# A change to a kernel

A Trainium2 kernel in Tile. Each change is traced through the code before it is run; then its result is given, and at the end why.

## The inputs

From the reference program:

~~~python
D_MODEL = 1024
BATCH = 1
SEQ = 256
DEPTH = 2
PLE_DIM = 256
N_EVEN = (DEPTH + 1) // 2
N_ODD = DEPTH // 2
DA_HEADS = 4
DA_HEAD_DIM = 64
DA_V_DIM = 2 * DA_HEAD_DIM
DA_QK_WIDTH = DA_HEADS * 2 * DA_HEAD_DIM
DA_WIDTH = DA_HEADS * DA_V_DIM
HG_HEADS = 4
HG_KDIM = 128
HG_VDIM = 128
HG_KWIDTH = HG_HEADS * HG_KDIM
HG_WIDTH = HG_HEADS * HG_VDIM
HG_CHUNK = 64
DL_HEADS = 16
DL_HEAD_DIM = D_MODEL // DL_HEADS
DL_PAIRS = ((128, 1), (512, 4), (2048, 16))
FFN_DIM = 4 * D_MODEL
ROPE_THETA = 500000.0
ROT_DIM = 64 // 4
ALPHA = (2 * DEPTH) ** 0.25
BETA = (8 * DEPTH) ** -0.25
LN_EPS = 1e-5
Q_BLOCK = 128
GRID_W = 64
CTX_LEN = 256
HEAD_DIM = 64
GLA_HEADS = 4
NA_HEADS = 6
SWA_HEADS = 6
SWA_KV_HEADS = 2
GLA_W = GLA_HEADS * HEAD_DIM
NA_W = NA_HEADS * HEAD_DIM
SWA_W = SWA_HEADS * HEAD_DIM
SWA_KV_W = SWA_KV_HEADS * HEAD_DIM
MIX_WIDTH = GLA_W + NA_W + SWA_W
GLA_RANK = 16
GLA_TAU = 16.0
GLA_CHUNK = 64
NA_KH = 8
NA_KW = 16
NA_QW = 16
NA_CB = NA_KW + NA_QW
def setup_inputs(seed=0):
    out = dict(first_inputs(seed))
    for name, value in second_inputs(seed + 1).items():
        if name != "x":
            out[name + "_2"] = value
    return out
def setup_inputs(seed=0):
    import zlib
    import numpy as np
    out = dict(_drawn_inputs(seed))
    spreads = {}
    factors = {'da_lambda': 8.0,
     'da_subln_g': 8.0,
     'hg_lb_logits': 8.0,
     'hg_norm_g': 8.0,
     'ple_norm_g': 4.135,
     'norm_mix_2': 4.272,
     'norm_ffn_2': 3.006,
     'gla_wa2_f_2': 2.898,
     'gla_norm_2': 8.0,
     'na_rpb_2': 8.0,
     'swa_sink_2': 8.0}
    for name, (base, spread) in spreads.items():
        noise = np.random.default_rng([zlib.crc32(name.encode()), seed]).standard_normal(out[name].shape)
        drawn = base * np.exp(spread * noise) if base else spread * noise
        out[name] = jnp.asarray(drawn.astype(out[name].dtype))
    for name, factor in factors.items():
        out[name] = (out[name] * factor).astype(out[name].dtype)
    return out
~~~

## The kernel

This version passes the check below. Parts that the changes do not touch are left out, as marked.

~~~python
import math
from contextlib import ExitStack
import numpy as np
import concourse.bass as bass
import concourse.tile as tile
from concourse import mybir
from concourse._compat import with_exitstack
F32 = mybir.dt.float32
F32R = mybir.dt.float32r
U32 = mybir.dt.uint32
AF = mybir.ActivationFunctionType
ALU = mybir.AluOpType
AX = mybir.AxisListType
P = 128
D = 1024
KD = 8
ALPHA = 4.0 ** 0.25
NEG = -1.0e30
DFF = 2816
MARK = lambda lab: None
CST = {}
_off = 0
# ... lines 23 to 29 left out
CST_W = _off
# ... lines 31 to 33 left out
    def put(name, a):
        o, w = CST[name]
        c[:, o:o + w] = a
# ... lines 37 to 58 left out
    def two(a):
        return a.reshape(2, P, -1).transpose(1, 0, 2).reshape(P, -1)
# ... lines 61 to 75 left out
def body(ctx: ExitStack, tc: tile.TileContext, A: dict, out: bass.AP):
    nc = tc.nc
    sb = ctx.enter_context(tc.tile_pool(name="sb", bufs=1))
    psp = ctx.enter_context(tc.tile_pool(name="psp", bufs=1, space=bass.MemoryType.PSUM))
    cnt = [0]
    def T(shape, dt, tag, bufs=1):
        cnt[0] += 1
        return sb.tile(list(shape), dt, name=f"{tag}_{cnt[0]}", tag=tag, bufs=bufs)
    PB = {"acc": 4, "sc": 2, "sm": 1, "fil": 1}
    def PT(tag, shape=(P, 512)):
        cnt[0] += 1
        return psp.tile(list(shape), F32, name=f"{tag}_{cnt[0]}", tag=tag, bufs=PB[tag])
    NT2 = 11
    NA4 = 6
    NX = 3
    NC4 = 3
    def t2(shape, dt=F32):
        return T(shape, dt, "t2", NT2)
    def a4(shape, dt=F32):
        return T(shape, dt, "a4", NA4)
    def c4(shape, dt=F32):
        return T(shape, dt, "c4", NC4)
    mm = nc.tensor.matmul
    V = nc.vector
    S = nc.scalar
    cst = T([P, CST_W], F32, "cst")
    nc.sync.dma_start(cst, A["cst"])
    def C(name):
        o, w = CST[name]
        return cst[:, o:o + w]
    ident = C("ident")
    msk = C("gU").rearrange("p (d n) -> p d n", d=2).bitcast(U32)
    sel = C("sel")
    mhalf = T([P, 4], F32, "mhalf")
    V.memset(mhalf, -0.5)
    def tr(o, i):
        n = i.shape[0]
        nc.tensor.transpose(o, i, ident[:n, :n])
    x = [T([P, D], F32, "x", NX) for _ in range(2)]
    for t in range(2):
        nc.sync.dma_start(x[t], A["x"][0, t * P:(t + 1) * P, :])
    prow = T([96, P], F32, "t2", NT2)
    PRM = ("ln1_g", "ln1_b", "ln2_g", "ln2_b", "norm_mix_2", "norm_ffn_2")
    for i, n in enumerate(PRM):
        nc.sync.dma_start(prow[16 * i:16 * (i + 1), :], A[n].rearrange("l (k p) -> (l k) p", p=P))
    crow = T([16, P], F32, "t2", NT2)
    nc.sync.dma_start(crow[0:8, :], A["c_2"].rearrange("o (k p) -> (o k) p", p=P))
    nc.sync.dma_start(crow[8:16, :], A["c_ctx_2"].rearrange("(k p) -> k p", p=P))
    pt = PT("sm")
    tr(pt[:, 0:96], prow)
    tr(pt[:, 96:112], crow)
    prm = T([P, 6, 2, KD], F32, "prm")
    V.tensor_copy(prm.rearrange("p a l k -> p (a l k)"), pt[:, 0:96])
    cT = T([P, KD, 32], F32, "cT")
    V.memset(cT, 0.0)
    S.activation(cT[:, :, 0:2].rearrange("p k s -> p s k"), pt[:, 96:112].rearrange("p (s k) -> p s k", s=2), AF.Silu)
    def PR(name, l):
        return prm[:, PRM.index(name), l, :]
    class WeightStream:
        NRAW, NSPLIT, AHEAD = 3, 4, 3
        def __init__(self, units):
            self.units, self.used, self.made, self.tiles = units, 0, 0, {}
        def emit(self):
            w, k0, kc, c0, n = self.units[self.made]
            raw = T([P, kc, n], F32, "wr", self.NRAW)
            nc.sync.dma_start(raw, w[k0 * P:(k0 + kc) * P, c0:c0 + n].rearrange("(k p) n -> p k n", p=P))
            hi = T([P, kc, n], F32R, "wh", self.NSPLIT)
            S.copy(hi, raw)
            lo = T([P, kc, n], F32R, "wl", self.NSPLIT)
            V.tensor_tensor(lo, raw, hi, ALU.subtract)
            self.tiles[self.made] = (hi, lo)
            self.made += 1
        def get(self):
            while self.made <= min(self.used + self.AHEAD, len(self.units) - 1):
                self.emit()
            self.used += 1
            return self.tiles.pop(self.used - 1)
    def run(program):
        ws = WeightStream([u for units, _ in program for u in units])
        for units, fn in program:
            fn(*[ws.get() for _ in units])
    def do(fn, *args):
        return ((), lambda: fn(*args))
    def weave(a, b, ahead=False):
        out, j = [], 0
        for i, it in enumerate(a):
            if not ahead:
                out.append(it)
            while j < len(b) and (j + 1) * len(a) <= (i + 1) * len(b):
                out.append(b[j])
                j += 1
            if ahead:
                out.append(it)
        return out + b[j:]
    wcache = {}
    def wk(name, l):
        if (name, l) not in wcache:
            wcache[name, l] = A[name][l]
        return wcache[name, l]
    def proj(w, kdim, chunks, xs, evac, t_outer=(), tag="acc"):
        items = []
        def mms(o, x, wt, u):
            (xh, xl, t), (wh, wl) = x, wt
            for kk in range(2):
                k = 2 * u + kk
                mm(o, xh[:, k, t, :], wh[:, kk, :], start=(k == 0), stop=False)
                mm(o, xh[:, k, t, :], wl[:, kk, :], start=False, stop=False)
                mm(o, xl[:, k, t, :], wh[:, kk, :], start=False, stop=(k == kdim - 1))
        nu = kdim // 2
        for ci, (c0, n) in enumerate(chunks):
            units = [(w, 2 * u, 2, c0, n) for u in range(nu)]
            if ci in t_outer:
                def whole(*wts, ci=ci, n=n):
                    for i, x in enumerate(xs()):
                        ps = PT(tag)[:, 0:n]
                        for u in range(nu):
                            mms(ps, x, wts[u], u)
                        evac(ci, i, ps)
                items.append((units, whole))
            else:
                held = []
                for u in range(nu):
                    def part(wt, ci=ci, n=n, u=u, held=held):
                        x = xs()
                        if u == 0:
                            held.extend(PT(tag)[:, 0:n] for _ in x)
                        for i in range(len(x)):
                            mms(held[i], x[i], wt, u)
                        if u == nu - 1:
                            for i in range(len(x)):
                                evac(ci, i, held[i])
                    items.append(([units[u]], part))
        return items
    def split_evac(hi, lo, ps, scale=None):
        S.copy(hi, ps)
        V.tensor_tensor(lo, ps, hi, ALU.subtract)
# ... lines 212 to 228 left out
    def rsqrt_eps(ms, n, eps, tag="st"):
        v = T([P, n], F32, tag + "a", 4)
        V.tensor_scalar(v, ms, eps, None, ALU.add)
        r = T([P, n], F32, tag + "b", 4)
        nc.gpsimd.tensor_tensor(r, v, mhalf[:, 0:n], ALU.pow)
        return r
    def layer_norm(s, g, b, xT, t):
        st = T([P, 2, 6], F32, "bn", 2)
        for hf in range(2):
# ... lines 238 to 246 left out
    def rms_full(xt, n, tag, eps=1e-6):
        ms = T([P, 1], F32, tag + "ms", 2)
        S.activation(n, xt, AF.Square, scale=1.0 / 32.0, accum_out=ms)
        r = rsqrt_eps(ms, 1, eps, tag + "st")
        V.tensor_scalar(n, xt, r, None, ALU.mult)
    def head_rms(ps, nh, hd, eps, tag):
        ms = T([P, nh], F32, tag + "ms", 2)
        junk = t2([P, nh * hd])
        for h in range(nh):
            S.activation(junk[:, h * hd:(h + 1) * hd], ps[:, h, :], AF.Square, scale=1.0 / math.sqrt(hd),
                         accum_out=ms[:, h:h + 1])
        return rsqrt_eps(ms, nh, eps, tag + "st")
    def masked(ps3, d):
        a = t2([P, 4, P])
        nc.gpsimd.memset(a, 0.0)
        V.copy_predicated(a, msk[:, d:d + 1, :].to_broadcast([P, 4, P]), ps3)
        return a
    OUTC = [(0, 512), (512, 512)]
    def new_xT(tag="x"):
        return (T([P, KD, 2, P], F32R, tag + "h"), T([P, KD, 2, P], F32R, tag + "l"))
    def tiles_of(box):
        return lambda: [(box["T"][0], box["T"][1], t) for t in range(2)]
    class Rot:
        def __init__(self, *tags):
            self.tags, self.i = tags, 0
        def __call__(self, shape=(P, 512)):
            self.i += 1
            return PT(self.tags[(self.i - 1) % len(self.tags)], shape)
    def q4(ps):
        return ps.rearrange("p (k n) -> p k n", k=4)
# ... lines 277 to 287 left out
    def qkT_evac(ps, dst, t, scale, n):
        tl = t2([P, n // 64, 64])
        fl = tl.rearrange("p a b -> p (a b)")
        S.copy(fl, ps)
        rope1(tl, t, n // 64)
        pt = PT("sm")
        p3 = pt[:, 0:n].rearrange("p (k n) -> p k n", n=P)
        for j in range(n // P):
            tr(p3[:, j, :], fl[:, j * P:(j + 1) * P])
        S.activation(dst[:, :, t * P:(t + 1) * P], p3, AF.Copy, scale=scale)
    def softmax_pair(ps, mask, nk):
        s = t2([P, 2, 256])
        mx = T([P, 2], F32, "mx", 4)
        sm = T([P, 2], F32, "sm_", 4)
# ... lines 302 to 308 left out
        return s, r
    def pipeline(steps, first, second):
        got = {}
        def at(i):
            if i < len(steps):
                got[i] = first(*steps[i])
            if i > 0:
                second(*steps[i - 1], *got.pop(i - 1))
        return [do(at, i) for i in range(len(steps) + 1)]
    def even_mixer(xs, y):
# ... lines 319 to 352 left out
        def evac_hf(ci, t, ps):
            sg = t2([P, 512])
            S.activation(sg, ps, AF.Sigmoid)
            V.tensor_tensor(sg, sg, st["oml"], ALU.mult)
            V.tensor_tensor(sg, sg, st["lb"], ALU.add)
            V.tensor_scalar(st["kk"][:, t, :], sg, -1.0, 1.0, ALU.mult, ALU.add)
            S.activation(st["lf"][:, t, :], sg, AF.Ln)
        def evac_hq(ci, t, ps):
            S.activation(st["qq"][:, t, :], ps, AF.Silu)
# ... lines 362 to 393 left out
        def hg1c(t):
            e1, e2, e3, e4, dec = hgq[t]
            p3 = q4(rot())
            for h in range(4):
                mm(p3[:, h, :], e2[:, h, :], e1[:, h, :], start=True, stop=True)
            hgq[t] = (e3, e4.rearrange("p h n -> p (h n)"), dec, masked(p3, 0))
        def evac_hi(ci, t, ps):
            if t == 0:
                st["vv"] = a4([P, 2, 512])
            S.copy(st["vv"][:, t, :], ps)
        def hg2(t):
# ... lines 405 to 430 left out
            hgo[t] = oo
        def out_norm(o3, t, gain, blk):
            r = head_rms(o3, 4, P, 1e-5, "h4")
            yy = t2([P, 4, P])
# ... lines 435 to 441 left out
        def evac_hg(ci, t, ps):
            gg = t2([P, 4, P])
            S.activation(gg.rearrange("p h n -> p (h n)"), ps, AF.Silu)
            V.tensor_tensor(gg, gg, st["hgg"].unsqueeze(1).to_broadcast([P, 4, P]), ALU.mult)
            out_norm(hgo[t], t, gg, 4)
        def evac_q(ci, t, ps):
            if t == 0:
                st["q"] = a4([P, 4, 256])
            qkT_evac(ps, st["q"], t, 0.125, 512)
        def evac_k(ci, t, ps):
            if t == 0:
                st["k"] = a4([P, 4, 256])
            qkT_evac(ps, st["k"], t, 1.0, 512)
        def evac_v(ci, t, ps):
            if t == 0:
                st["v"] = a4([P, 2, 512])
            S.copy(st["v"][:, t, :], ps)
# ... lines 459 to 469 left out
        def da2(h, t, s):
            if h == 0:
                aTs[t] = a4([P, 4, P * (t + 1)])
            pt = PT("sm")
            for j in range(t + 1):
                tr(pt[:, j * P:(j + 1) * P], s[:, 0, j * P:(j + 1) * P])
            V.tensor_copy(aTs[t][:, h, :], pt[:, 0:P * (t + 1)])
        def da_out(t):
            va = st["v"]
            o3 = q4(PT("acc"))
            for h in range(4):
                for j in range(t + 1):
                    mm(o3[:, h, :], aTs[t][:, h, j * P:(j + 1) * P], va[:, j, h * P:(h + 1) * P],
                       start=(j == 0), stop=(j == t))
            out_norm(o3, t, st["subg"].unsqueeze(1).to_broadcast([P, 4, P]), 0)
        def chunk(i, ev, t_outer=()):
            return proj(w, 8, [(512 * i, 512)], xs, ev, t_outer)
        da = pipeline([(h, t) for t in range(2) for h in range(4)], da1, da2)
# ... lines 488 to 493 left out
    def odd_mixer(xs, y):
        w = wk("od_w_in", 0)
        st = {}
        def setup():
            y["T"] = new_xT("m")
        def evac(kind, half, j0, n):
            def f(ci, t, ps):
                key = kind, half
                if t == 0 and j0 == 0:
                    st[key] = a4([P, 2, 512] if kind == "v" else [P, 4, 256])
                if kind == "v":
                    S.copy(st[key][:, t, j0 * P:j0 * P + n], ps)
                else:
                    qkT_evac(ps, st[key][:, j0:j0 + n // P], t, 0.125 if kind == "q" else 1.0, n)
            return f
        def one(half, hp, t):
            q, k = st["q", half], st["k", half]
            nk = P * (t + 1)
            ps = [PT("sc") for _ in range(2)]
            for c in range(2):
                r = slice(64 * c, 64 * c + 64)
                mm(ps[c][:, 0:nk], q[r, hp, t * P:(t + 1) * P], k[r, hp, 0:nk], start=True, stop=True)
            s, rr = softmax_pair(ps, C("odd")[:, 256 - nk:256], nk)
            for c in range(2):
                V.tensor_scalar(s[:, c, 0:nk], s[:, c, 0:nk], rr[:, c:c + 1], None, ALU.mult)
            return (s,)
        def two(half, hp, t, s):
            v = st["v", half]
            nk = P * (t + 1)
            pt = PT("sm")
            p4 = pt[:, 0:2 * nk].rearrange("p (c j n) -> p c j n", c=2, n=P)
            for c in range(2):
                for j in range(t + 1):
                    tr(p4[:, c, j, :], s[:, c, j * P:(j + 1) * P])
            pT = t2([P, 2, t + 1, P])
            if t == 0:
                V.tensor_copy(pT, p4)
            else:
                S.copy(pT, p4)
            o = PT("acc")
            for j in range(t + 1):
                for c in range(2):
# ... lines 536 to 539 left out
        def group(half, j0, n, t_outer=()):
            out = []
            for i, kind in enumerate("qkv"):
                out += proj(w, 8, [(1024 * i + 512 * half + j0 * P, n)], xs, evac(kind, half, j0, n), t_outer if i == 0 else ())
            return out
        def steps(half, hps):
            return pipeline([(half, hp, t) for hp in hps for t in range(2)], one, two)
        return (
            [do(setup)] + group(0, 0, 512, (0,)) + weave(group(1, 0, 256), steps(0, range(4)))
            + weave(group(1, 2, 256), steps(1, range(2))) + steps(1, range(2, 4))
        )
    def bcast_row(row):
        b = T([P, D], F32, "bc", 2)
        nc.sync.dma_start(b, row.partition_broadcast(P))
        return b
    def block1_layer(l, xT, done, side_mix, side_ffn):
        y, xT2, xT3, st = {}, {}, {}, {}
        mixer = even_mixer if l == 0 else odd_mixer
        def ln_rows(n):
            st["g"], st["b"] = bcast_row(A[n + "_g"][l]), bcast_row(A[n + "_b"][l])
        def evac_out(ci, t, ps):
            cs = slice(ci * 512, (ci + 1) * 512)
            if ci == 0 and t == 0:
                xT2["T"] = new_xT()
            V.scalar_tensor_tensor(x[t][:, cs], x[t][:, cs], ALPHA, ps, ALU.mult, ALU.add)
            if ci == 1:
                layer_norm(x[t], st["g"], st["b"], xT2["T"], t)
        out = proj(wk("ev_w_out" if l == 0 else "od_w_out", 0), 8, OUTC, tiles_of(y), evac_out, (1,))
        w1, w2 = wk("ffn_w1", l), wk("ffn_w2", l)
        hid, acc, pss = {}, {}, {}
        NG = 8
        def up_part(g, u, wt):
            wh, wl = wt
            if u == 0:
                pss[g] = [PT("sc", (P, 2, 256)) for _ in range(2)]
            for b in range(4):
                o = pss[g][b // 2][:, b % 2, :]
                for kk in range(2):
                    k = 2 * u + kk
                    bs = slice(b * P, (b + 1) * P)
                    mh, ml = [m[:, k, :, :].rearrange("p t n -> p (t n)") for m in xT2["T"]]
                    mm(o, wh[:, kk, bs], mh, start=(k == 0 and b % 2 == 0), stop=False, skip_group_check=True)
                    mm(o, wh[:, kk, bs], ml, start=False, stop=False, skip_group_check=True)
                    mm(o, wl[:, kk, bs], mh, start=False, stop=(k == 7), skip_group_check=True)
            if u == 3:
                hh, hl = a4([P, 4, 256], F32R), a4([P, 4, 256], F32R)
                for i, ps in enumerate(pss.pop(g)):
                    r = t2([P, 2, 256])
                    S.activation(r, ps, AF.Relu)
                    S.activation(r, r, AF.Square)
                    S.copy(hh[:, 2 * i:2 * i + 2, :], r)
                    V.tensor_tensor(hl[:, 2 * i:2 * i + 2, :], r, hh[:, 2 * i:2 * i + 2, :], ALU.subtract)
                hid[g] = (hh, hl)
        def down_part(g, h, *us):
            hh, hl = hid[g]
            if h == 0:
                acc[g] = [[PT("acc") for _ in range(2)] for _ in range(2)]
            for t in range(2):
                ts_ = slice(t * P, (t + 1) * P)
                for n in range(2):
                    wh, wl = us[n]
                    o = acc[g][t][n]
                    for kk in range(2):
                        b = 2 * h + kk
                        mm(o, hh[:, b, ts_], wh[:, kk, :], start=(b == 0), stop=False)
                        mm(o, hh[:, b, ts_], wl[:, kk, :], start=False, stop=False)
                        mm(o, hl[:, b, ts_], wh[:, kk, :], start=False, stop=(b == 3))
                    if h == 1:
                        cs = slice(n * 512, (n + 1) * 512)
                        if g == 0:
                            V.scalar_tensor_tensor(x[t][:, cs], x[t][:, cs], ALPHA, o, ALU.mult, ALU.add)
                        else:
                            V.tensor_tensor(x[t][:, cs], x[t][:, cs], o, ALU.add)
                if h == 1 and g == NG - 1:
                    if t == 0:
                        xT3["T"] = new_xT()
                    layer_norm(x[t], st["g"], st["b"], xT3["T"], t)
        def up(g):
            return [([(w1, 2 * u, 2, 512 * g, 512)], lambda wt, u=u: up_part(g, u, wt)) for u in range(4)]
        def down(g):
            return [([(w2, 4 * g + 2 * h, 2, 512 * n, 512) for n in range(2)],
                     lambda *us, h=h: down_part(g, h, *us)) for h in range(2)]
        blocks = [up(0)]
        for g in range(1, NG):
            blocks += [up(g), down(g - 1)]
        blocks += [down(NG - 1)]
        ffn = [it for blk in weave(blocks, side_ffn) for it in (blk if isinstance(blk, list) else [blk])]
        pT, e, ms = {}, [], []
        def ple_in():
            st["pl"] = bcast_row(A["ple_norm_g"][l])
            pT["T"] = (t2([P, 2, 2, P], F32R), t2([P, 2, 2, P], F32R))
            for t in range(2):
                pr = t2([P, 256])
                nc.sync.dma_start(pr, A["p"][l, 0, t * P:(t + 1) * P, :])
                ps = PT("sm")
                p3 = ps[:, 0:256].rearrange("p (k n) -> p k n", k=2)
                for j in range(2):
                    tr(p3[:, j, :], pr[:, j * P:(j + 1) * P])
                split_evac(pT["T"][0][:, :, t, :], pT["T"][1][:, :, t, :], p3)
                e.append(a4([P, D]))
                ms.append(T([P, 2], F32, "plms", 2))
        def evac_p(ci, t, ps):
            cs = slice(ci * 512, (ci + 1) * 512)
            S.copy(e[t][:, cs], ps)
            j = t2([P, 512])
            S.activation(j, ps, AF.Square, scale=1.0 / 32.0, accum_out=ms[t][:, ci:ci + 1])
            if ci == 1:
                V.tensor_tensor(ms[t][:, 0:1], ms[t][:, 0:1], ms[t][:, 1:2], ALU.add)
                r = rsqrt_eps(ms[t][:, 0:1], 1, 1e-5, "pl")
                V.scalar_tensor_tensor(e[t], e[t], r, st["pl"], ALU.mult, ALU.mult)
        def evac_g(ci, t, ps):
            cs = slice(ci * 512, (ci + 1) * 512)
            sg = t2([P, 512])
            S.activation(sg, ps, AF.Sigmoid)
            V.tensor_tensor(sg, sg, e[t][:, cs], ALU.mult)
            V.tensor_tensor(x[t][:, cs], x[t][:, cs], sg, ALU.add)
            if ci == 1:
                done(t)
        def mark(s):
            return do(lambda: MARK(f"b1.{l} {s}"))
        return (
            [mark("mixer"), do(ln_rows, "ln1")] + weave(mixer(tiles_of(xT), y), side_mix) + [mark("out")] + out
            + [mark("ffn"), do(ln_rows, "ln2")] + ffn + [mark("ple"), do(ple_in)]
            + proj(wk("ple_w_proj", l), 2, OUTC, tiles_of(pT), evac_p)
            + proj(wk("ple_w_gate", l), 8, OUTC, tiles_of(xT3), evac_g, (0, 1))
        )
    def modulation(l, box, js):
        st = {}
        def part(j, u):
            if "mf" not in box:
                box["mf"] = T([P, 6, 2, KD], F32, "mf", 2)
            mf = box["mf"]
            if u == 0:
                st[j] = PT("fil")
            ps = st[j]
            for k in (2 * u, 2 * u + 1):
                raw = T([P, D], F32, "fr", 2)
                nc.gpsimd.dma_start(raw, A["w_mod_2"][l, k * P:(k + 1) * P, j * D:(j + 1) * D])
                for g in range(4):
                    mm(ps[32 * g:32 * g + 32, 0:256], cT[:, k, :], raw[:, 256 * g:256 * g + 256],
                       start=(k == 0), stop=(k == KD - 1), tile_position=(0, 32 * g))
            if u < 3:
                return
            bm = T([P, 256], F32, "gate" if j in (2, 5) else "bm", 4 if j in (2, 5) else 1)
            V.memset(bm, 0.0)
            for s in range(2):
                nc.gpsimd.dma_start(bm[s:P:32, :], A["b_mod_2"][l, j * D:(j + 1) * D].rearrange("(g n) -> g n", g=4))
            V.tensor_tensor(bm, ps[:, 0:256], bm, ALU.add)
            if j in (2, 5):
                box[j] = bm
            else:
                pf = PT("fil")
                for cb in range(2):
                    mm(pf[:, cb * 8:cb * 8 + 8], bm[:, cb * P:(cb + 1) * P], sel, start=True, stop=True)
                V.tensor_copy(mf[:, j, :, :].rearrange("p s (g c) -> p s g c", c=2),
                              pf[:, 0:16].rearrange("p (c s g) -> p s g c", c=2, s=2))
                if j in (1, 4):
                    ng = PR("norm_mix_2" if j == 1 else "norm_ffn_2", l)
                    for s in range(2):
                        V.scalar_tensor_tensor(mf[:, j, s, :], mf[:, j, s, :], 1.0, ng, ALU.add, ALU.mult)
        return [do(part, j, u) for j in js for u in range(4)]
    def gate_row(bm, s):
        gt = T([P, D], F32, "bc", 2)
        for hf in range(2):
            pg = PT("fil")
            for g in range(2):
                c = s * 4 + 2 * hf + g
                mm(pg[:, g * 256:(g + 1) * 256], sel[:, c:c + 1].to_broadcast([P, P]), bm, start=True, stop=True)
            V.tensor_copy(gt[:, hf * 512:(hf + 1) * 512], pg)
        return gt
    def rms_mod(xt, xT, t, s, mf, j, new):
        n = new([P, D])
        rms_full(xt, n, "c" if s else "")
        to_xT(n, xT[0], xT[1], t, "sm", mf[:, j + 1, s, :], mf[:, j, s, :])
    def new_x(shape):
        return T(shape, F32, "x", NX)
    class Stream:
        def __init__(self, s):
            self.s = s
            self.ctx = s == 1
            self.p = "c" if self.ctx else ""
            self.big = c4 if self.ctx else a4
            self.tmp = Rot("sm", "fil") if self.ctx else Rot("sm", "acc")
            self.sc = ("sm", "fil") if self.ctx else ("sc", "sc")
            self.pt = Rot("acc") if self.ctx else Rot("sm", "acc")
            self.gy = {}
    def layer2_params(l, pr):
        pr["glan"] = T([P, 256], F32, "glan")
        nc.gpsimd.dma_start(pr["glan"], A["gla_norm_2"][l].partition_broadcast(P))
        w2 = T([33, 512], F32, "w2c")
        V.memset(w2, 0.0)
        nc.gpsimd.dma_start(w2[0:16, 0:256], A["gla_wa2_f_2"][l])
        nc.gpsimd.dma_start(w2[16:32, 256:512], A["gla_wa2_b_2"][l])
        nc.gpsimd.dma_start(w2[32:33, 0:256], A["gla_ba_f_2"][l].unsqueeze(0))
        nc.gpsimd.dma_start(w2[32:33, 256:512], A["gla_ba_b_2"][l].unsqueeze(0))
        pr["w2"] = w2
        sk = T([P, 6], F32, "sink_", 2)
        nc.gpsimd.dma_start(sk, A["swa_sink_2"][l].partition_broadcast(P))
        pr["sink"] = sk
    def gla(e, pr, init, need_out):
        rot = e.tmp
        la_, ep_, en_, dec_, aT_, css, states, fin = {}, {}, {}, {}, {}, {}, {}, {}
# ... lines 742 to 856 left out
        items = []
# ... lines 858 to 860 left out
    def gla_out(e, y):
        for t in range(2):
            p3 = e.tmp()[:, 0:256].rearrange("p (k n) -> p k n", k=2)
            for j in range(2):
                tr(p3[:, j, :], e.gy[t][:, j * P:(j + 1) * P])
            yh, yl = y["T"]
            split_evac(yh[:, 0:2, t, :], yl[:, 0:2, t, :], p3)
# ... lines 868 to 878 left out
    def attention(e, pr, l, hps, ctxkv, y):
        W = 256 if e.ctx else 512
# ... lines 881 to 957 left out
        return pipeline([(hp, t) for hp in hps for t in range(2)], one, two)
    def in_chunks(e, pr, w, xs, need_q, t_outer=False):
        def heads(tok, dst, t, scale, n):
            p3 = e.tmp()[:, 0:n * P].rearrange("p (k n) -> p k n", n=P)
            for j in range(n):
                tr(p3[:, j, :], tok[:, j * P:(j + 1) * P])
            S.activation(dst[:, :, t * P:(t + 1) * P], p3, AF.Copy, scale=scale)
        def qk(ci, t, ps):
            if t == 0:
                e.qk = e.big([P, 2, 512])
            S.copy(e.qk[:, t, 0:512] if need_q else e.qk[:, t, 256:512], ps)
        def vg(ci, t, ps):
            if t == 0:
                g = e.big([P, 2, 2, 256])
                e.v, e.sg = g[:, 0], g[:, 1]
            S.copy(e.v[:, t, :], ps[:, 0:256])
            if need_q:
                S.activation(e.sg[:, t, :], ps[:, 256:512], AF.Silu)
                V.tensor_tensor(e.sg[:, t, :], e.sg[:, t, :], pr["glan"], ALU.mult)
        def z(ci, t, ps):
# ... lines 978 to 988 left out
            if need_q:
                heads(tk[:, 32:416], e.nq, t, 0.125, 3)
        def nk(ci, t, ps):
            if t == 0:
                e.nk = T([P, 3, 256], F32, "ck1") if e.ctx else e.big([P, 3, 256])
            tk = t2([P, 512])
            V.tensor_copy(tk[:, 0:384], ps)
            heads(tk, e.nk, t, 1.0, 3)
        def nv(ci, t, ps):
            if t == 0:
                e.nv = T([P, 2, 384], F32, "ck2") if e.ctx else e.big([P, 2, 384])
            S.copy(e.nv[:, t, :], ps)
        def sq(ci, t, ps):
            if t == 0:
                e.sq = e.big([P, 3, 256])
# ... lines 1004 to 1009 left out
            heads(tk, e.sq, t, 0.125, 3)
        def skv(ci, t, ps):
            if t == 0:
                e.sk = T([P, 2, 256], F32, e.p + "skT")
# ... lines 1014 to 1031 left out
    xc = {}
    def ctx_first(pr, box):
        e = Stream(1)
        cx, cy = {}, {}
        def norm(t):
            if t == 0:
                MARK("ctx in")
                cx["T"] = new_xT("m")
            xt = c4([P, D])
            nc.sync.dma_start(xt, A["ctx_2"][0, t * P:(t + 1) * P, :])
            rms_mod(xt, cx["T"], t, 1, box["mf"], 0, c4)
        chunk = in_chunks(e, pr, wk("w_in_2", 0), tiles_of(cx), True)
        first = [do(norm, 0), do(norm, 1)] + [chunk(n) for n in ("qk", "vg", "z")]
        first += weave([chunk(n) for n in ("nk", "nv")], gla(e, pr, None, True))
        first += [chunk(n) for n in ("sq", "skv")]
        def start():
            MARK("ctx attn")
            cy["T"] = new_xT("m")
            gla_out(e, cy)
        def load():
            MARK("ctx out")
            cy["g"] = gate_row(box[2], 1)
            for t in range(2):
                xc[t] = c4([P, D])
                nc.sync.dma_start(xc[t], A["ctx_2"][0, t * P:(t + 1) * P, :])
        def evac(ci, t, ps):
            cs = slice(ci * 512, (ci + 1) * 512)
            w = t2([P, 512])
            V.tensor_tensor(w, ps, cy["g"][:, cs], ALU.mult)
            V.tensor_tensor(xc[t][:, cs], xc[t][:, cs], w, ALU.add)
        second = [do(start)] + attention(e, pr, 0, range(6), None, cy) + [do(load)]
        second += [proj(wk("w_out_2", 0), 8, [c], tiles_of(cy), lambda ci, t, ps, i=i: evac(i, t, ps))
                   for i, c in enumerate(OUTC)]
        return e, first, second
    def block2_layer(l, xT, pr, box, ce, done, side):
        e = Stream(0)
        y, xT2, cx, st = {}, {}, {}, {}
        w = wk("w_in_2", l)
        ns = 2 if l == 0 else 1
        prog = []
        def mark(s):
            return do(lambda: MARK(f"b2.{l} {s}"))
        chunk = in_chunks(e, pr, w, tiles_of(xT), True)
        def start():
            y["T"] = new_xT("m")
        if l == 1:
            ce = Stream(1)
            def cnorm(t):
                if t == 0:
                    cx["T"] = new_xT("m")
                rms_mod(xc[t], cx["T"], t, 1, box["mf"], 0, a4)
            cchunk = in_chunks(ce, pr, w, tiles_of(cx), False)
            prog += [mark("ctx in"), do(cnorm, 0), do(cnorm, 1)]
            for n in ("qk", "vg", "z"):
                prog += cchunk(n)
            prog += weave(cchunk("nk") + cchunk("nv") + cchunk("skv"), gla(ce, pr, None, False))
        prog += [mark("in")] + chunk("z", (0,)) + chunk("nk") + chunk("nv") + [do(start), mark("in+na")]
        prog += weave(chunk("skv") + chunk("sq") + chunk("qk") + chunk("vg"), attention(e, pr, l, range(3), ce, y))
        prog += [mark("swa+gla")]
        prog += weave(weave(attention(e, pr, l, range(3, 6), ce, y), gla(e, pr, lambda: ce.fin, True)), side)
        prog += [do(gla_out, e, y), mark("out")]
        def rows():
            xT2["T"] = new_xT()
            st["g1"] = gate_row(box[2], 0)
        def evac(ci, t, ps):
            cs = slice(ci * 512, (ci + 1) * 512)
            v = t2([P, 512])
            V.tensor_tensor(v, ps, st["g1"][:, cs], ALU.mult)
            V.tensor_tensor(x[t][:, cs], x[t][:, cs], v, ALU.add)
            if ci == 1:
                rms_mod(x[t], xT2["T"], t, 0, box["mf"], 3, new_x)
        prog += [do(rows)] + proj(wk("w_out_2", l), 8, OUTC, tiles_of(y), evac, (1,)) + [mark("ffn")]
        wg, wu, wd = wk("w_gate_2", l), wk("w_up_2", l), wk("w_down_2", l)
        NG = DFF // 256
        hid, pss, acc = {}, {}, {}
        def cnorm2(t):
            if t == 0:
                cx["T"] = new_xT("m")
            rms_mod(xc[t], cx["T"], t, 1, box["mf"], 3, a4)
        if ns == 2:
            prog += [do(cnorm2, 0), do(cnorm2, 1)]
        crot = Rot("sm", "fil")
        def up_part(g, m, u, wt):
            wh, wl = wt
            if m == 0 and u == 0:
                pss[g] = [[(crot if s else Rot("sc"))((P, 2, 256)) for _ in range(2)] for s in range(ns)]
            for s in range(ns):
                for b in range(2):
                    o = pss[g][s][m][:, b, :]
                    bs = slice(b * P, (b + 1) * P)
                    for kk in range(4):
                        k = 4 * u + kk
                        mh, ml = [q[:, k, :, :].rearrange("p t n -> p (t n)") for q in (cx if s else xT2)["T"]]
                        mm(o, wh[:, kk, bs], mh, start=(k == 0 and b == 0), stop=False, skip_group_check=True)
                        mm(o, wh[:, kk, bs], ml, start=False, stop=False, skip_group_check=True)
                        mm(o, wl[:, kk, bs], mh, start=False, stop=(k == 7), skip_group_check=True)
            if m == 1 and u == 1:
                hh, hl = a4([P, ns, 2, 256], F32R), a4([P, ns, 2, 256], F32R)
                for s in range(ns):
                    r = t2([P, 2, 256])
                    S.activation(r, pss[g][s][0], AF.Silu)
                    V.tensor_tensor(r, pss[g][s][1], r, ALU.mult)
                    S.copy(hh[:, s], r)
                    V.tensor_tensor(hl[:, s], r, hh[:, s], ALU.subtract)
                hid[g] = (hh, hl)
        def down_part(g, *us):
            hh, hl = hid.pop(g)
            if g == 0:
                acc["y"] = [[PT("acc") for _ in range(2)] for _ in range(2)]
                if ns == 2:
                    acc["c"] = [a4([P, D]) for _ in range(2)]
            if g == NG - 1:
                st["g2"] = gate_row(box[5], 0)
            for s in range(ns):
                for t in range(2):
                    ts_ = slice(t * P, (t + 1) * P)
                    for n in range(2):
                        cs = slice(n * 512, (n + 1) * 512)
                        wh, wl = us[n]
                        o = crot() if s else acc["y"][t][n]
                        for kk in range(2):
                            f = (kk == 0) and (s == 1 or g == 0)
                            en = (kk == 1) and (s == 1 or g == NG - 1)
                            mm(o, hh[:, s, kk, ts_], wh[:, kk, :], start=f, stop=False)
                            mm(o, hh[:, s, kk, ts_], wl[:, kk, :], start=False, stop=False)
                            mm(o, hl[:, s, kk, ts_], wh[:, kk, :], start=False, stop=en)
                        if s == 0 and g == NG - 1:
                            v = t2([P, 512])
                            V.tensor_tensor(v, o, st["g2"][:, cs], ALU.mult)
                            V.tensor_tensor(x[t][:, cs], x[t][:, cs], v, ALU.add)
                            if n == 1:
                                done(t)
                        elif s == 1 and g == 0:
                            V.tensor_copy(acc["c"][t][:, cs], o)
                        elif s == 1:
                            V.tensor_tensor(acc["c"][t][:, cs], acc["c"][t][:, cs], o, ALU.add)
            if ns == 2 and g == NG - 1:
                g2c = gate_row(box[5], 1)
                for t in range(2):
                    V.tensor_tensor(acc["c"][t], acc["c"][t], g2c, ALU.mult)
                    V.tensor_tensor(xc[t], xc[t], acc["c"][t], ALU.add)
        def up(g):
            return [([(wt, 4 * u, 4, 256 * g, 256)], lambda t_, m=m, u=u: up_part(g, m, u, t_))
                    for m, wt in enumerate((wg, wu)) for u in range(2)]
        def down(g):
            return [([(wd, 2 * g, 2, 512 * n, 512) for n in range(2)], lambda *us: down_part(g, *us))]
        prog += up(0)
        for g in range(1, NG):
            prog += up(g) + down(g - 1)
        return prog + down(NG - 1)
    boxes = [{}, {}]
    prs = [{}, {}]
    xTs = [{} for _ in range(4)]
    def to_next(i):
        def done(t):
            if i < 4 and t == 0:
                xTs[i]["T"] = new_xT()
            if i < 2:
                to_xT(x[t], xTs[i]["T"][0], xTs[i]["T"][1], t, "sm")
            elif i < 4:
                rms_mod(x[t], xTs[i]["T"], t, 0, boxes[i - 2]["mf"], 0, new_x)
            else:
                o = new_x([P, D])
                rms_full(x[t], o, "")
                V.tensor_tensor(o, o, last["fn"], ALU.mult)
                nc.sync.dma_start(out[0, t * P:(t + 1) * P, :], o)
        return done
    last = {}
    def begin():
        MARK("begin")
        layer2_params(0, prs[0])
        for t in range(2):
            to_next(0)(t)
    ce, ctx_a, ctx_b = ctx_first(prs[0], boxes[0])
    program = [do(begin)]
    program += block1_layer(0, xTs[0], to_next(1), modulation(0, boxes[0], (0, 1, 2)), ctx_a)
    program += block1_layer(1, xTs[1], to_next(2), modulation(0, boxes[0], (3, 4, 5)) + modulation(1, boxes[1], (0, 1, 2)),
                            ctx_b)
    program += block2_layer(0, xTs[2], prs[0], boxes[0], ce, to_next(3), modulation(1, boxes[1], (3, 4, 5)))
    program += [do(layer2_params, 1, prs[1])]
    program += block2_layer(1, xTs[3], prs[1], boxes[1], None, to_next(4), [])
    program.insert(-2, do(lambda: last.update(fn=bcast_row(A["final_norm_2"]))))
    run(program)
_INS = [
    "x", "p", "ev_w_in", "ev_w_out", "da_lambda", "da_subln_g", "hg_lb_logits", "hg_norm_g", "od_w_in", "od_w_out",
    "ln1_g", "ln1_b", "ffn_w1", "ffn_w2", "ln2_g", "ln2_b", "ple_w_proj", "ple_w_gate", "ple_norm_g", "c_2", "ctx_2",
    "c_ctx_2", "w_mod_2", "b_mod_2", "norm_mix_2", "norm_ffn_2", "w_in_2", "gla_wa2_f_2", "gla_ba_f_2",
    "gla_wa2_b_2", "gla_ba_b_2", "gla_norm_2", "swa_sink_2", "w_out_2", "w_gate_2", "w_up_2", "w_down_2",
    "final_norm_2",
]
def layout(inputs):
# ... lines 1223 to 1231 left out
    arrays["na_bias"] = np.ascontiguousarray(b.reshape(2, 3, 2, 2, P, 256).transpose(0, 1, 4, 2, 3, 5))
    arrays["cst"] = shape_constants()
    return arrays
def kernel(**inputs):
    import concourse.bacc as _bacc
    import concourse.tile as _tile
    from concourse.bass_utils import run_bass_kernel_spmd as _run
    nc = _bacc.Bacc("TRN2", target_bir_lowering=False, num_devices=1)
    arrays, args = {}, {}
    for name, a in layout(inputs).items():
        arrays[f"in_{name}_dram"] = a
        args[name] = nc.dram_tensor(f"in_{name}_dram", a.shape, mybir.dt.from_np(a.dtype), kind="ExternalInput").ap()
    o = nc.dram_tensor("out_0_dram", (1, 256, D), F32, kind="ExternalOutput").ap()
    with _tile.TileContext(nc) as tc:
        body(tc, args, o)
    r = _run(nc, [arrays], core_ids=[0])
    return r.results[0]["out_0_dram"]
~~~

## The check

Each version is built for the chip and then run in the instruction-level simulator with its race detector on. The run must end, and the outputs must be finite and agree with the reference within bounds. A version can fail by a data race, a semaphore race, a deadlock, NaN or inf, wrong values, a read of memory that it has not written, or a refusal by the build. The simulator fills memory that was never written with NaN and refuses most reads of bytes that still belong to an earlier tile. Tile gives a tile its slot at its first write; tiles of one tag take their slots in the order in which the code first writes them, while other ready work may be reordered; a deadlock over slots is found when the kernel is built.

## Change 1, to the kernel above

~~~diff
--- before.py
+++ after.py
@@ -99,11 +99,14 @@
     V = nc.vector
     S = nc.scalar
     cst = T([P, CST_W], F32, "cst")
-    nc.sync.dma_start(cst, A["cst"])
+    ident = T([P, P], F32, "ident")
+    nc.sync.dma_start(ident, A["cst"][:, 0:P])
+    x = [T([P, D], F32, "x", NX) for _ in range(2)]
+    for t in range(2):
+        nc.sync.dma_start(x[t], A["x"][0, t * P:(t + 1) * P, :])
     def C(name):
         o, w = CST[name]
         return cst[:, o:o + w]
-    ident = C("ident")
     msk = C("gU").rearrange("p (d n) -> p d n", d=2).bitcast(U32)
     sel = C("sel")
     mhalf = T([P, 4], F32, "mhalf")
@@ -111,24 +114,20 @@
     def tr(o, i):
         n = i.shape[0]
         nc.tensor.transpose(o, i, ident[:n, :n])
-    x = [T([P, D], F32, "x", NX) for _ in range(2)]
-    for t in range(2):
-        nc.sync.dma_start(x[t], A["x"][0, t * P:(t + 1) * P, :])
-    prow = T([96, P], F32, "t2", NT2)
-    PRM = ("ln1_g", "ln1_b", "ln2_g", "ln2_b", "norm_mix_2", "norm_ffn_2")
-    for i, n in enumerate(PRM):
-        nc.sync.dma_start(prow[16 * i:16 * (i + 1), :], A[n].rearrange("l (k p) -> (l k) p", p=P))
-    crow = T([16, P], F32, "t2", NT2)
-    nc.sync.dma_start(crow[0:8, :], A["c_2"].rearrange("o (k p) -> (o k) p", p=P))
-    nc.sync.dma_start(crow[8:16, :], A["c_ctx_2"].rearrange("(k p) -> k p", p=P))
-    pt = PT("sm")
-    tr(pt[:, 0:96], prow)
-    tr(pt[:, 96:112], crow)
-    prm = T([P, 6, 2, KD], F32, "prm")
-    V.tensor_copy(prm.rearrange("p a l k -> p (a l k)"), pt[:, 0:96])
+    PRM = ("norm_mix_2", "norm_ffn_2")
+    prm = T([P, 2, 2, KD], F32, "prm")
     cT = T([P, KD, 32], F32, "cT")
-    V.memset(cT, 0.0)
-    S.activation(cT[:, :, 0:2].rearrange("p k s -> p s k"), pt[:, 96:112].rearrange("p (s k) -> p s k", s=2), AF.Silu)
+    def params():
+        prow = T([48, P], F32, "t2", NT2)
+        V.memset(cT, 0.0)
+        for i, n in enumerate(PRM):
+            nc.sync.dma_start(prow[16 * i:16 * (i + 1), :], A[n].rearrange("l (k p) -> (l k) p", p=P))
+        nc.sync.dma_start(prow[32:40, :], A["c_2"].rearrange("o (k p) -> (o k) p", p=P))
+        nc.sync.dma_start(prow[40:48, :], A["c_ctx_2"].rearrange("(k p) -> k p", p=P))
+        pt = PT("fil")
+        tr(pt[:, 0:48], prow)
+        V.tensor_copy(prm.rearrange("p a l k -> p (a l k)"), pt[:, 0:32])
+        S.activation(cT[:, :, 0:2].rearrange("p k s -> p s k"), pt[:, 32:48].rearrange("p (s k) -> p s k", s=2), AF.Silu)
     def PR(name, l):
         return prm[:, PRM.index(name), l, :]
     class WeightStream:
@@ -150,8 +149,9 @@
                 self.emit()
             self.used += 1
             return self.tiles.pop(self.used - 1)
+    stream = {}
     def run(program):
-        ws = WeightStream([u for units, _ in program for u in units])
+        ws = stream["w"] = WeightStream([u for units, _ in program for u in units])
         for units, fn in program:
             fn(*[ws.get() for _ in units])
     def do(fn, *args):
@@ -167,6 +167,22 @@
             if ahead:
                 out.append(it)
         return out + b[j:]
+    def side_by_side(groups, side):
+        n = sum(len(items) for _, items in groups)
+        out, i, j = [], 0, 0
+        for fine, items in groups:
+            for a, it in enumerate(items):
+                out.append(it)
+                i += 1
+                end = a == len(items) - 1
+                while j < len(side) and j * n < i * len(side):
+                    if not end and (isinstance(side[j], list) or not fine or a % 2):
+                        break
+                    out += side[j] if isinstance(side[j], list) else [side[j]]
+                    j += 1
+        for it in side[j:]:
+            out += it if isinstance(it, list) else [it]
+        return out
     wcache = {}
     def wk(name, l):
         if (name, l) not in wcache:
@@ -552,7 +568,7 @@
         b = T([P, D], F32, "bc", 2)
         nc.sync.dma_start(b, row.partition_broadcast(P))
         return b
-    def block1_layer(l, xT, done, side_mix, side_ffn):
+    def block1_layer(l, xT, done, side):
         y, xT2, xT3, st = {}, {}, {}, {}
         mixer = even_mixer if l == 0 else odd_mixer
         def ln_rows(n):
@@ -619,11 +635,11 @@
         def down(g):
             return [([(w2, 4 * g + 2 * h, 2, 512 * n, 512) for n in range(2)],
                      lambda *us, h=h: down_part(g, h, *us)) for h in range(2)]
-        blocks = [up(0)]
+        blocks = [(True, up(0))]
         for g in range(1, NG):
-            blocks += [up(g), down(g - 1)]
-        blocks += [down(NG - 1)]
-        ffn = [it for blk in weave(blocks, side_ffn) for it in (blk if isinstance(blk, list) else [blk])]
+            blocks += [(True, up(g)), (False, down(g - 1))]
+        blocks += [(False, down(NG - 1))]
+        ffn = side_by_side(blocks[:1], side["first"]) + side_by_side(blocks[1:], side["ffn"])
         pT, e, ms = {}, [], []
         def ple_in():
             st["pl"] = bcast_row(A["ple_norm_g"][l])
@@ -658,8 +674,8 @@
         def mark(s):
             return do(lambda: MARK(f"b1.{l} {s}"))
         return (
-            [mark("mixer"), do(ln_rows, "ln1")] + weave(mixer(tiles_of(xT), y), side_mix) + [mark("out")] + out
-            + [mark("ffn"), do(ln_rows, "ln2")] + ffn + [mark("ple"), do(ple_in)]
+            [mark("mixer"), do(ln_rows, "ln1")] + weave(mixer(tiles_of(xT), y), side["mix"]) + [mark("out")] + out
+            + [mark("ffn"), do(ln_rows, "ln2")] + ffn + side["last"] + [mark("ple"), do(ple_in)]
             + proj(wk("ple_w_proj", l), 2, OUTC, tiles_of(pT), evac_p)
             + proj(wk("ple_w_gate", l), 8, OUTC, tiles_of(xT3), evac_g, (0, 1))
         )
@@ -1081,14 +1097,19 @@
                     cx["T"] = new_xT("m")
                 rms_mod(xc[t], cx["T"], t, 1, box["mf"], 0, a4)
             cchunk = in_chunks(ce, pr, w, tiles_of(cx), False)
+            prog += [mark("in")] + chunk("z", (0,)) + chunk("nk") + chunk("nv")
             prog += [mark("ctx in"), do(cnorm, 0), do(cnorm, 1)]
             for n in ("qk", "vg", "z"):
                 prog += cchunk(n)
-            prog += weave(cchunk("nk") + cchunk("nv") + cchunk("skv"), gla(ce, pr, None, False))
-        prog += [mark("in")] + chunk("z", (0,)) + chunk("nk") + chunk("nv") + [do(start), mark("in+na")]
-        prog += weave(chunk("skv") + chunk("sq") + chunk("qk") + chunk("vg"), attention(e, pr, l, range(3), ce, y))
+            prog += weave(cchunk("nk") + cchunk("nv") + cchunk("skv") + chunk("skv"), gla(ce, pr, None, False))
+            dense = ("sq", "qk", "vg")
+        else:
+            prog += [mark("in")] + chunk("z", (0,)) + chunk("nk") + chunk("nv")
+            dense = ("skv", "sq", "qk", "vg")
+        prog += [do(start), mark("in+na")]
+        prog += weave([it for n in dense for it in chunk(n)], attention(e, pr, l, range(3), ce, y))
         prog += [mark("swa+gla")]
-        prog += weave(weave(attention(e, pr, l, range(3, 6), ce, y), gla(e, pr, lambda: ce.fin, True)), side)
+        prog += weave(weave(attention(e, pr, l, range(3, 6), ce, y), gla(e, pr, lambda: ce.fin, True)), side["swa"])
         prog += [do(gla_out, e, y), mark("out")]
         def rows():
             xT2["T"] = new_xT()
@@ -1111,11 +1132,11 @@
         if ns == 2:
             prog += [do(cnorm2, 0), do(cnorm2, 1)]
         crot = Rot("sm", "fil")
-        def up_part(g, m, u, wt):
+        def up_part(g, m, u, wt, ss):
             wh, wl = wt
             if m == 0 and u == 0:
-                pss[g] = [[(crot if s else Rot("sc"))((P, 2, 256)) for _ in range(2)] for s in range(ns)]
-            for s in range(ns):
+                pss[g] = {s: [(crot if s else Rot("sc"))((P, 2, 256)) for _ in range(2)] for s in ss}
+            for s in ss:
                 for b in range(2):
                     o = pss[g][s][m][:, b, :]
                     bs = slice(b * P, (b + 1) * P)
@@ -1127,22 +1148,22 @@
                         mm(o, wl[:, kk, bs], mh, start=False, stop=(k == 7), skip_group_check=True)
             if m == 1 and u == 1:
                 hh, hl = a4([P, ns, 2, 256], F32R), a4([P, ns, 2, 256], F32R)
-                for s in range(ns):
+                for s in ss:
                     r = t2([P, 2, 256])
                     S.activation(r, pss[g][s][0], AF.Silu)
                     V.tensor_tensor(r, pss[g][s][1], r, ALU.mult)
                     S.copy(hh[:, s], r)
                     V.tensor_tensor(hl[:, s], r, hh[:, s], ALU.subtract)
                 hid[g] = (hh, hl)
-        def down_part(g, *us):
+        def down_part(g, us, ss):
             hh, hl = hid.pop(g)
             if g == 0:
                 acc["y"] = [[PT("acc") for _ in range(2)] for _ in range(2)]
                 if ns == 2:
                     acc["c"] = [a4([P, D]) for _ in range(2)]
-            if g == NG - 1:
+            if g == NG - 1 and 0 in ss:
                 st["g2"] = gate_row(box[5], 0)
-            for s in range(ns):
+            for s in ss:
                 for t in range(2):
                     ts_ = slice(t * P, (t + 1) * P)
                     for n in range(2):
@@ -1165,20 +1186,24 @@
                             V.tensor_copy(acc["c"][t][:, cs], o)
                         elif s == 1:
                             V.tensor_tensor(acc["c"][t][:, cs], acc["c"][t][:, cs], o, ALU.add)
-            if ns == 2 and g == NG - 1:
+            if g == NG - 1 and 1 in ss:
                 g2c = gate_row(box[5], 1)
                 for t in range(2):
                     V.tensor_tensor(acc["c"][t], acc["c"][t], g2c, ALU.mult)
                     V.tensor_tensor(xc[t], xc[t], acc["c"][t], ALU.add)
-        def up(g):
-            return [([(wt, 4 * u, 4, 256 * g, 256)], lambda t_, m=m, u=u: up_part(g, m, u, t_))
+        def up(g, ss):
+            return [([(wt, 4 * u, 4, 256 * g, 256)], lambda t_, m=m, u=u: up_part(g, m, u, t_, ss))
                     for m, wt in enumerate((wg, wu)) for u in range(2)]
-        def down(g):
-            return [([(wd, 2 * g, 2, 512 * n, 512) for n in range(2)], lambda *us: down_part(g, *us))]
-        prog += up(0)
-        for g in range(1, NG):
-            prog += up(g) + down(g - 1)
-        return prog + down(NG - 1)
+        def down(g, ss):
+            return [([(wd, 2 * g, 2, 512 * n, 512) for n in range(2)], lambda *us: down_part(g, us, ss))]
+        both = tuple(range(ns))
+        prog += up(0, both) + side["first"]
+        for g in range(1, NG - 1):
+            prog += up(g, both) + down(g - 1, both)
+        prog += up(NG - 1, (0,)) + down(NG - 2, both) + down(NG - 1, (0,))
+        if ns == 2:
+            prog += up(NG - 1, (1,)) + down(NG - 1, (1,))
+        return prog
     boxes = [{}, {}]
     prs = [{}, {}]
     xTs = [{} for _ in range(4)]
@@ -1199,17 +1224,22 @@
     last = {}
     def begin():
         MARK("begin")
-        layer2_params(0, prs[0])
+        for _ in range(WeightStream.NRAW):
+            stream["w"].emit()
+        nc.sync.dma_start(cst, A["cst"])
         for t in range(2):
             to_next(0)(t)
+        params()
+        layer2_params(0, prs[0])
     ce, ctx_a, ctx_b = ctx_first(prs[0], boxes[0])
     program = [do(begin)]
-    program += block1_layer(0, xTs[0], to_next(1), modulation(0, boxes[0], (0, 1, 2)), ctx_a)
-    program += block1_layer(1, xTs[1], to_next(2), modulation(0, boxes[0], (3, 4, 5)) + modulation(1, boxes[1], (0, 1, 2)),
-                            ctx_b)
-    program += block2_layer(0, xTs[2], prs[0], boxes[0], ce, to_next(3), modulation(1, boxes[1], (3, 4, 5)))
+    def mod(l, *js):
+        return modulation(l, boxes[l], js)
+    program += block1_layer(0, xTs[0], to_next(1), dict(mix=mod(0, 0, 1), first=mod(0, 2), ffn=ctx_a, last=mod(0, 3)))
+    program += block1_layer(1, xTs[1], to_next(2), dict(mix=mod(0, 4, 5), first=mod(1, 0), ffn=ctx_b, last=mod(1, 1)))
+    program += block2_layer(0, xTs[2], prs[0], boxes[0], ce, to_next(3), dict(swa=mod(1, 2, 3), first=mod(1, 4)))
     program += [do(layer2_params, 1, prs[1])]
-    program += block2_layer(1, xTs[3], prs[1], boxes[1], None, to_next(4), [])
+    program += block2_layer(1, xTs[3], prs[1], boxes[1], None, to_next(4), dict(swa=mod(1, 5), first=[]))
     program.insert(-2, do(lambda: last.update(fn=bcast_row(A["final_norm_2"]))))
     run(program)
 _INS = [
@@ -1242,7 +1272,7 @@
         arrays[f"in_{name}_dram"] = a
         args[name] = nc.dram_tensor(f"in_{name}_dram", a.shape, mybir.dt.from_np(a.dtype), kind="ExternalInput").ap()
     o = nc.dram_tensor("out_0_dram", (1, 256, D), F32, kind="ExternalOutput").ap()
-    with _tile.TileContext(nc) as tc:
+    with _tile.TileContext(nc, schedule_with_timeline_sim=True) as tc:
         body(tc, args, o)
     r = _run(nc, [arrays], core_ids=[0])
     return r.results[0]["out_0_dram"]
~~~

### Trace

1. Hunks in order.
- `ident` becomes its own [128,128] tile, loaded from `A["cst"][:, 0:P]`. The `x` loads move up and the `cst` load moves into `begin`.
- Parameter rows shrink to 48 partitions in `params()`, with PSUM tag "fil" instead of "sm".
- `stream["w"]` exposes the weight stream.
- `side_by_side` is a new interleaver for block 1's FFN.
- `block1_layer` takes `side` with mix, first, ffn and last.
- Block 2 layer 1 runs its own z, nk, nv before the context chunks, and skv beside `gla(ce)`.
- Block 2's FFN gets `ss` and splits the last group.
- `begin` emits three weight units, then loads `cst`, `x` transposes, `params` and `layer2_params`.
- Modulation parts are redistributed, and the TileContext gets a keyword.

2. Are `ident` and `cst` written before they are read? `ident` is loaded before the program runs. `msk` and `sel` are only views until then, and `begin` starts the `cst` load before `to_next(0)`. The `CST` order is left out, so it is not visible that column 0 starts the identity. Nothing printed contradicts it.

3. `params()`: rows 0:32 are the two norms, 32:40 `c_2`, 40:48 `c_ctx_2`. The transpose uses `ident[:48,:48]`. Columns 0:32 go to `prm` (2*2*8 = 32) and 32:48 to `cT`. The `cT` memset precedes the activation. Printed `PR` calls name only the two retained norms. These operands are legal.

4. Weight stream: `begin` makes units 0, 1, 2. The first `get` has used=0, so the test `3 <= 3` emits unit 3. That makes four split pairs for `NSPLIT` = 4, the same lead as before. Raw tiles rotate through three slots and each is freed by its copy and subtract. This closes.

5. Modulation availability: the context norm in layer 0's FFN needs mf 0 and 1, made in the mixer. `load` needs `box[2]`, made in "first" of layer 0. Block 2 layer 0 needs mf 3, 4 and `box[5]`, made by layer 0's "last" and layer 1's mix. Box 1 gets 0, 1 in block 1 layer 1, then 2, 3, 4 in block 2 layer 0, and 5 in layer 1's swa part before `gate_row(box[5], 0)`. Tag "gate" holds four tiles over four slots. Each value exists in time.

6. Could "fil" be held by modulation while something else needs it? In "first" of block 1 only `up(0)` runs beside it, using "sc". In block 2, `mod(1, 4)` follows `up(0, both)`, whose final part has read the context PSUM tiles. No crossing there.

7. Block 2's tail, layer 0: `up(10,(0,))`, `down(9, both)`, `down(10,(0,))`, `up(10,(1,))`, `down(10,(1,))`. "a4" holds two `acc["c"]` plus two pairs, six of six; `hid.pop` is followed by a fresh pair. `hh[:, 1]` is written before it is read. The `start` and `stop` flags for `acc["y"]` still fall on groups 0 and 10. Sound.

8. Block 2 layer 1 order: the context "m" tiles are finished before `start` makes `y["T"]`. `skv` uses tag `e.p + "skT"`, so the streams differ. The z chunk's tags are in left-out lines, so that remains open.

9. Now `side_by_side` with `ctx_b` in block 1 layer 1. `second` has start (index 0), attention items 1 to 13 (six hp by two t, plus one), `load` at 14, and two `proj` lists at 15 and 16: 17 entries. The groups `blocks[1:]` are `up(1)`, `down(0)`, ..., `up(7)`, `down(6)`, `down(7)`: seven ups of 4 and eight downs of 2, so n = 44.
- First group: i=1 has a=0 and breaks; i=2 inserts index 0 (0 < 34) and stops at 44 < 34.
- Middle: at the end of `up(4)` i=22, limit 374, so indices through 8 (352) are out.
- After `down(5)`: i=36, limit 612, index 13 (572) is out, index 14 (616) is not.
- `up(7)`, a=1: i=38, limit 646, `load` is inserted.
- `up(7)` end: i=40, limit 680, index 15 (660) is inserted.
- `down(6)` end: i=42, limit 714, index 16 (704) is inserted.
- Only then comes `down(7)`.

10. Which slots does `load` need? `cy["g"] = gate_row(box[2], 1)` allocates `T([P, D], F32, "bc", 2)`. Before the FFN, `do(ln_rows, "ln2")` writes `st["g"]` and `st["b"]`, both from `bcast_row` with tag "bc", 2. They fill both slots. Their reader is `layer_norm(x[t], st["g"], st["b"], xT3["T"], t)` under `h == 1 and g == NG - 1`, in `down(7)`. The body of `layer_norm` is partly unseen, but both tiles are handed to it. So `gt` gets no slot until `down(7)` has run its norm.

11. Can `down(7)` run meanwhile? The context output `proj` at index 15 has no `t_outer`, so `held` takes two "acc" tiles and writes them. They are freed only by `V.tensor_tensor(w, ps, cy["g"][:, cs], ALU.mult)`, which needs `gt`. "acc" has four slots. `down(6)` then asks for four: two are free, and the third must wait for a held context tile. `down(7)`'s four come later in the same tag. Reordering other ready work does not help, since first writes within "acc" keep code order.

12. Was the earlier layout subject to the same cycle? There `weave` had 16 blocks against 17 entries: after i=14 the test `(j+1)*16 <= 255` admits 15 entries, so `load` came before `down(7)`, but both projections came after it. `load` alone only waited on "bc", while `down(7)` finished, ran `layer_norm` and freed the rows. The new proportion moves the projections ahead of `down(6)` and `down(7)`, and this difference creates the cycle.

13. Layer 0's FFN runs `ctx_a`, whose visible parts allocate no "bc" tile, so it does not meet this first.

14. Weighing: the cycle is `gt` waits for the ln2 rows, these wait for `down(7)`, it waits for "acc" behind `down(6)`, and that waits for the context tiles that wait for `gt`. It is independent of timing and arises at slot allocation. The unseen z tags and the `CST` order are weaker doubts. The expected failure is a slot deadlock found at build.

Verdict before the run: it deadlocks (chance of passing: 5 in 100).

### Result

The version deadlocked.

~~~text
DeadlockException: Deadlock detected!
Tile w2c_2680_14450 (needed by I-14451, InstMemset from kernel.py::746) is waiting for a slot of tag 'w2c' of pool 'sb' (bufs=1); all of that tag's slots are held by w2c_26_133.
Tile zT_2695_14507 (needed by I-14508, InstMemset from kernel.py::997) is waiting for a slot of tag 'zT' of pool 'sb' (bufs=1); all of that tag's slots are held by zT_1877_9078.
Tile glan_2679_14448 (needed by I-14449, InstDMACopy from kernel.py::744) is waiting for a slot of tag 'glan' of pool 'sb' (bufs=1); all of that tag's slots are held by glan_25_131.
Tile fr_1777_8666 (needed by I-8667, InstDMACopy from kernel.py::693) is waiting for a slot of tag 'fr' of pool 'sb' (bufs=2); all of that tag's slots are held by fr_1775_8654, fr_1776_8660.
Tile bm_2209_10624 (needed by I-10625, InstMemset from kernel.py::700) is waiting for a slot of tag 'bm' of pool 'sb' (bufs=1); all of that tag's slots are held by bm_1783_8702.
Tile bc_1678_8162 (needed by I-8166, InstTensorCopy from kernel.py::724) is waiting for a slot of tag 'bc' of pool 'sb' (bufs=2); all of that tag's slots are held by bc_1301_6217, bc_1302_6219.
Tile fil_1680_8167 (needed by I-8168, InstMatmult from kernel.py::723) is waiting for a slot of tag 'fil' of pool 'psp' (bufs=1); all of that tag's slots are held by fil_1679_8163.
Tile acc_1750_8529 (needed by I-8533, InstMatmult from kernel.py::620) is waiting for a slot of tag 'acc' of pool 'psp' (bufs=4); all of that tag's slots are held by acc_1699_8283, acc_1700_8284, acc_1731_8443, acc_1732_8444.
Tile wh_1748_8525 (needed by I-8526, InstTensorCopy from kernel.py::142) is waiting for a slot of tag 'wh' of pool 'sb' (bufs=4); all of that tag's slots are held by wh_1734_8459, wh_1737_8477, wh_1740_8495, wh_1745_8519.
Tile wr_1796_8735 (needed by I-8736, InstDMACopy from kernel.py::140) is waiting for a slot of tag 'wr' of pool 'sb' (bufs=3); all of that tag's slots are held by wr_1747_8523, wr_1754_8557, wr_1757_8563.
[cut]
~~~

## Trying a fix

Step 14 found the cycle: `bc_1678` waits for the ln2 rows `bc_1301` and `bc_1302`, which wait for `down(7)`. One correction: `down(6)` finished. Both projections' pairs, `acc_1699`/`acc_1700` and `acc_1731`/`acc_1732`, block `acc_1750` of `down(7)`. With the ln2 rows written before the FFN, gate and projections must follow it. The message is cut.

~~~diff
--- before.py
+++ after.py
@@ -1237,5 +1237,6 @@
         return modulation(l, boxes[l], js)
     program += block1_layer(0, xTs[0], to_next(1), dict(mix=mod(0, 0, 1), first=mod(0, 2), ffn=ctx_a, last=mod(0, 3)))
-    program += block1_layer(1, xTs[1], to_next(2), dict(mix=mod(0, 4, 5), first=mod(1, 0), ffn=ctx_b, last=mod(1, 1)))
+    tail = [ctx_b[-3]] + ctx_b[-2] + ctx_b[-1]
+    program += block1_layer(1, xTs[1], to_next(2), dict(mix=mod(0, 4, 5), first=mod(1, 0), ffn=ctx_b[:-3], last=mod(1, 1) + tail))
     program += block2_layer(0, xTs[2], prs[0], boxes[0], ce, to_next(3), dict(swa=mod(1, 2, 3), first=mod(1, 4)))
     program += [do(layer2_params, 1, prs[1])]
~~~

After `down(7)` the norm frees both "bc" slots, so the gate row can be written and each projection frees its two "acc" tiles. No tile is added. The 14 attention entries still fit before `down(7)`, and `mod(1, 1)` releases "fil" before `load` takes it. The main risk lies later: if the left-out z chunk shares one tag between the two streams, the new order in block 2 layer 1 could deadlock. A stream prefix is likely, so a pass is favoured. Chance of passing: 77 in 100.

The patched version passed the check.

The pass confirms that `down(7)` can run once the gate row and both projections come after it; it was not run on a chip. The patch cures the fault. It gives up the context output's place beside the FFN, though the attention stays there. The 14 entries that stay are `start` and 13 attention items, and the last of them goes in after `down(6)`. The try's "must" is too strict for the gate: before the change `load` stood ahead of `down(7)`, and that version passed. No run tried that order in the changed kernel, nor one projection alone ahead of `down(7)`, whose pair would leave the two "acc" slots with which `down(6)` got through. The "likely" stream prefix is a guess at left-out lines.

## Why change 1 failed

The rule comes from the check's slot order: a tag's tiles take slots in code order of first write, so earlier steps may not hold so many of a tag's slots that a later step cannot run, while they wait for slots that only this later step releases. Before the change `weave` put `load` ahead of `down(7)` but both projections after it, so `down(7)` could finish and free the rows.

On a chip. The build stops while the instructions are being ordered, so no program exists and nothing reaches a chip.

The trace in hindsight. The forecast was right. Steps 9 to 12 decided it, and their item counts (17, 44) and products (616, 660, 704) recount correctly. Step 9 misreads the inner test, though: `a % 2` breaks at odd `a` before a group's end, so at a=0 of a fine group a side entry that is not a list can be inserted. Index 0 therefore goes in at i=1, and `load` goes in after the first item of `up(7)`, at i=37 with limit 629, not at i=38. The numbering from `bc_1678` to `acc_1699` fits three further items of `up(7)` between them. The order of `load`, the two projections and `down(7)` is unchanged by this. Step 11 is false at "the third must wait for a held context tile": `down(6)`'s third tile can take a slot freed by its own first two, whose h = 1 matmuls are independent. The second context pair already holds slots, which confirms that `down(6)` got through. So "Reordering other ready work does not help" is false for `down(6)` and holds only for `down(7)`. Step 12 is wrong at "ahead of `down(6)` and `down(7)`" for the second projection, which comes between the two. Step 14 repeats the error with "waits for "acc" behind `down(6)`". The patched version keeps the z order and the `ident` slice, which settles the doubts of steps 2 and 8 for this check. Those steps, and the norm body in step 10, rested on left-out lines.

To carry over. When an interleaver changes, recount where each moved item lands, and check whether the items ahead of a block hold so many slots of a tag that the block cannot run, while they wait for slots that only that block releases.
